# Placement of the last right-hand-operand split in the first unit's slot schedule of the Strassen-style projection

A Trainium2 kernel in Tile, reviewed for correctness before it was run.

## The reference

~~~python
import jax, jax.numpy as jnp
from jax import lax
import numpy as np
D_MODEL = 1024
BATCH = 1
SEQ = 2048
DEPTH = 1
D_MIX = 2 * D_MODEL
D_POOL = D_MIX // 2
D_MLSTM = D_MIX - D_POOL
POOL_WINDOWS = (2, 4, 8, 16)
N_POOL_GROUPS = len(POOL_WINDOWS)
POOL_GROUP_DIM = D_POOL // N_POOL_GROUPS
N_HEADS = 4
HEAD_DIM = D_MLSTM // N_HEADS
QKV_BLOCK = 4
N_QKV_BLOCKS = D_MLSTM // QKV_BLOCK
CONV_WIDTH = 5
CHUNK = 128
N_DIRS = 2
EPS = 1e-6
NEG_INF = -1e30
kernel_name = "hymba_pool_mlstm_bidir_block"
def rms_norm(x, g):
    xf = x.astype(jnp.float32)
    y = xf * lax.rsqrt(jnp.mean(xf * xf, axis=-1, keepdims=True) + EPS)
    return (y * g.astype(jnp.float32)).astype(x.dtype)
def window_mean_minus_self(u, w):
    S = u.shape[1]
    left = (w - 1) // 2
    right = w - 1 - left
    uf = u.astype(jnp.float32)
    cs = jnp.concatenate([jnp.zeros_like(uf[:, :1]), jnp.cumsum(uf, axis=1)], axis=1)
    t = np.arange(S)
    lo = np.maximum(t - left, 0)
    hi = np.minimum(t + right, S - 1)
    total = cs[:, hi + 1] - cs[:, lo]
    count = (hi - lo + 1).astype(np.float32)[None, :, None]
    return (total / count - uf).astype(u.dtype)
def pool_mixer(u, pool_w, pool_scale):
    B, S, _ = u.shape
    ug = u.reshape(B, S, N_POOL_GROUPS, POOL_GROUP_DIM)
    pooled = jnp.stack([window_mean_minus_self(ug[:, :, g], w) for g, w in enumerate(POOL_WINDOWS)], axis=2)
    mixed = jnp.einsum('bsgc,gcd->bsgd', pooled, pool_w).reshape(B, S, D_POOL)
    return mixed * pool_scale
def centred_depthwise_conv(u, w, b):
    K, C = w.shape
    pad = K // 2
    y = lax.conv_general_dilated(u, w[:, None, :].astype(u.dtype), window_strides=(1,),
                                 padding=[(pad, pad)], dimension_numbers=('NWC', 'WIO', 'NWC'),
                                 feature_group_count=C)
    return y + b
def headwise(u, w):
    B, S, _ = u.shape
    return jnp.einsum('bsni,nio->bsno', u.reshape(B, S, w.shape[0], w.shape[1]), w).reshape(B, S, -1)
def mlstm_chunkwise(q, k, v, log_i, log_f):
    B, H, S, d = q.shape
    nc = S // CHUNK
    def to_chunks(a):
        return jnp.moveaxis(a.reshape(B, H, nc, CHUNK, *a.shape[3:]), 2, 0)
    qc, kc, vc, ic, fc = map(to_chunks, (q, k, v, log_i, log_f))
    lower_tri = jnp.tril(jnp.ones((CHUNK, CHUNK), dtype=bool))
    def step(carry, xs):
        C, n, m = carry
        qj, kj, vj, ij, fj = xs
        b = jnp.cumsum(fj, axis=-1)
        log_inter = b + m[..., None]
        log_D = b[..., :, None] - b[..., None, :] + ij[..., None, :]
        log_D = jnp.where(lower_tri, log_D, NEG_INF)
        m_t = jnp.maximum(log_inter, jnp.max(log_D, axis=-1))
        inter_w = jnp.exp(log_inter - m_t)
        s = jnp.einsum('bhtd,bhsd->bhts', qj, kj) * jnp.exp(log_D - m_t[..., None])
        num = jnp.einsum('bhts,bhse->bhte', s, vj) + inter_w[..., None] * jnp.einsum('bhtd,bhde->bhte', qj, C)
        den = jnp.sum(s, axis=-1) + inter_w * jnp.einsum('bhtd,bhd->bht', qj, n)
        h = num / jnp.maximum(jnp.abs(den), jnp.exp(-m_t))[..., None]
        bL = b[..., -1]
        log_s = bL[..., None] - b + ij
        m_new = jnp.maximum(bL + m, jnp.max(log_s, axis=-1))
        decay = jnp.exp(bL + m - m_new)
        ws = jnp.exp(log_s - m_new[..., None])
        C_new = decay[..., None, None] * C + jnp.einsum('bhs,bhsd,bhse->bhde', ws, kj, vj)
        n_new = decay[..., None] * n + jnp.einsum('bhs,bhsd->bhd', ws, kj)
        return (C_new, n_new, m_new), h
    init = (jnp.zeros((B, H, d, d), jnp.float32), jnp.zeros((B, H, d), jnp.float32),
            jnp.zeros((B, H), jnp.float32))
    _, hs = lax.scan(step, init, (qc, kc, vc, ic, fc))
    return jnp.moveaxis(hs, 0, 2).reshape(B, H, S, d)
def mlstm_branch(u, conv_w, conv_b, w_q, w_k, w_v, w_gates, b_gates, mh_norm_w, skip_w):
    B, S, _ = u.shape
    c = jax.nn.silu(centred_depthwise_conv(u, conv_w, conv_b))
    q = headwise(c, w_q)
    k = headwise(c, w_k)
    v = headwise(u, w_v)
    qkv = jnp.concatenate([q, k, v], axis=-1).astype(jnp.float32)
    gates = jnp.einsum('bsc,ncg->nbsg', qkv, w_gates.astype(jnp.float32)) \
        + b_gates.astype(jnp.float32)[:, None, None, :]
    gates = jnp.transpose(gates, (0, 1, 3, 2))
    log_i = gates[:, :, :N_HEADS]
    log_f = jax.nn.log_sigmoid(gates[:, :, N_HEADS:])
    def heads(a):
        return a.reshape(B, S, N_HEADS, HEAD_DIM).transpose(0, 2, 1, 3).astype(jnp.float32)
    qh, kh, vh = heads(q), heads(k) * (HEAD_DIM ** -0.5), heads(v)
    h_fwd = mlstm_chunkwise(qh, kh, vh, log_i[0], log_f[0])
    h_bwd = jnp.flip(mlstm_chunkwise(jnp.flip(qh, 2), jnp.flip(kh, 2), jnp.flip(vh, 2),
                                     jnp.flip(log_i[1], -1), jnp.flip(log_f[1], -1)), 2)
    h = h_fwd + h_bwd
    mu = jnp.mean(h, axis=-1, keepdims=True)
    var = jnp.mean(jnp.square(h - mu), axis=-1, keepdims=True)
    h = (h - mu) * lax.rsqrt(var + EPS)
    h = h.transpose(0, 2, 1, 3).reshape(B, S, D_MLSTM)
    out = h * mh_norm_w.astype(jnp.float32) + skip_w.astype(jnp.float32) * c.astype(jnp.float32)
    return out.astype(u.dtype)
def setup_inputs(seed: int = 0) -> dict:
    key = jax.random.key(seed)
    ks = jax.random.split(key, 20)
    nrm = jax.random.normal
    f32 = jnp.float32
    x = nrm(ks[0], (BATCH, SEQ, D_MODEL), f32)
    norm_in_g = 1.0 + 0.1 * nrm(ks[1], (DEPTH, D_MODEL), f32)
    w_in = nrm(ks[2], (DEPTH, D_MODEL, 2 * D_MIX), f32) * D_MODEL ** -0.5
    pool_w = nrm(ks[3], (DEPTH, N_POOL_GROUPS, POOL_GROUP_DIM, POOL_GROUP_DIM), f32) * POOL_GROUP_DIM ** -0.5
    pool_scale = 1.0 + 0.1 * nrm(ks[4], (DEPTH, D_POOL), f32)
    conv_w = nrm(ks[5], (DEPTH, CONV_WIDTH, D_MLSTM), f32) * CONV_WIDTH ** -0.5
    conv_b = 0.01 * nrm(ks[6], (DEPTH, D_MLSTM), f32)
    w_q = nrm(ks[7], (DEPTH, N_QKV_BLOCKS, QKV_BLOCK, QKV_BLOCK), f32) * QKV_BLOCK ** -0.5
    w_k = nrm(ks[8], (DEPTH, N_QKV_BLOCKS, QKV_BLOCK, QKV_BLOCK), f32) * QKV_BLOCK ** -0.5
    w_v = nrm(ks[9], (DEPTH, N_QKV_BLOCKS, QKV_BLOCK, QKV_BLOCK), f32) * QKV_BLOCK ** -0.5
    w_gates = nrm(ks[10], (DEPTH, N_DIRS, 3 * D_MLSTM, 2 * N_HEADS), f32) * (3 * D_MLSTM) ** -0.5
    b_i = 0.1 * nrm(ks[11], (DEPTH, N_DIRS, N_HEADS), f32)
    b_f = jnp.linspace(3.0, 6.0, N_HEADS, dtype=f32) + 0.1 * nrm(ks[12], (DEPTH, N_DIRS, N_HEADS), f32)
    b_gates = jnp.concatenate([b_i, b_f], axis=-1)
    mh_norm_w = 1.0 + 0.1 * nrm(ks[13], (DEPTH, D_MLSTM), f32)
    skip_w = 1.0 + 0.1 * nrm(ks[14], (DEPTH, D_MLSTM), f32)
    w_out = nrm(ks[15], (DEPTH, D_MIX, D_MODEL), f32) * D_MIX ** -0.5
    norm_out_g = 1.0 + 0.1 * nrm(ks[16], (D_MODEL,), f32)
    return {"x": x, "norm_in_g": norm_in_g, "w_in": w_in, "pool_w": pool_w, "pool_scale": pool_scale,
            "conv_w": conv_w, "conv_b": conv_b, "w_q": w_q, "w_k": w_k, "w_v": w_v,
            "w_gates": w_gates, "b_gates": b_gates, "mh_norm_w": mh_norm_w, "skip_w": skip_w,
            "w_out": w_out, "norm_out_g": norm_out_g}
def reference(x, norm_in_g, w_in, pool_w, pool_scale, conv_w, conv_b, w_q, w_k, w_v,
              w_gates, b_gates, mh_norm_w, skip_w, w_out, norm_out_g):
    h = x
    for l in range(DEPTH):
        u = rms_norm(h, norm_in_g[l])
        proj = jnp.einsum('bsd,de->bse', u, w_in[l])
        pool_x, pool_z, m_x, m_z = jnp.split(proj, [D_POOL, 2 * D_POOL, 2 * D_POOL + D_MLSTM], axis=-1)
        y_pool = pool_mixer(pool_x, pool_w[l], pool_scale[l]) * jax.nn.silu(pool_z)
        y_m = mlstm_branch(m_x, conv_w[l], conv_b[l], w_q[l], w_k[l], w_v[l], w_gates[l],
                           b_gates[l], mh_norm_w[l], skip_w[l]) * jax.nn.silu(m_z)
        y = jnp.concatenate([y_pool.astype(h.dtype), y_m.astype(h.dtype)], axis=-1)
        h = h + jnp.einsum('bse,ed->bsd', y, w_out[l])
    return rms_norm(h, norm_out_g)
_drawn_inputs = setup_inputs
def setup_inputs(seed=0):
    import zlib
    import numpy as np
    out = dict(_drawn_inputs(seed))
    spreads = {}
    factors = {'conv_b': 4.176}
    for name, (base, spread) in spreads.items():
        noise = np.random.default_rng([zlib.crc32(name.encode()), seed]).standard_normal(out[name].shape)
        drawn = base * np.exp(spread * noise) if base else spread * noise
        out[name] = __import__('jax').numpy.asarray(drawn.astype(out[name].dtype))
    for name, factor in factors.items():
        out[name] = (out[name] * factor).astype(out[name].dtype)
    return out
~~~

## The kernel before

This version deadlocked:

~~~text
DeadlockException: Deadlock detected!
Tile wb_984 (needed by I-985, InstDMACopy from kernel.py::105) is waiting for a slot of tag 'wb' (without tag= or offset=, a tile's tag is its name) of pool 'ap' (bufs=8); all of that tag's slots are held by wb_554, wb_556, wb_558, wb_560, wb_704, wb_706, wb_708, wb_710.
If the tiles on a line above must be live at the same time, raise bufs= for their tag or give some of them another tag.
  line 1148, in kernel: with tile.TileContext(nc) as tc:
~~~

Parts that the change does not touch are left out, as marked.

~~~python
from contextlib import ExitStack
import numpy as np
import concourse.bass as bass
import concourse.tile as tile
from concourse import mybir
from concourse.masks import make_identity
from concourse._compat import with_exitstack
F32 = mybir.dt.float32
F32R = mybir.dt.float32r
AF = mybir.ActivationFunctionType
ALU = mybir.AluOpType
PSUM = bass.MemoryType.PSUM
DRAM = bass.MemoryType.DRAM
P = 128
S = 2048
D = 1024
KT = D // P
NB = 4
BT = S // NB
NH = 4
HD = 256
NC = S // P
E = HD + 2
EPS = 1e-6
BIG = 1e30
WINDOWS = (2, 4, 8, 16)
ENG = mybir.EngineType
FIRST = 7 * P
HALO = S // 2 - FIRST + 2
# ... lines 30 to 40 left out
EDGE, SPANS = edge_factors()
@with_exitstack
def hymba_block(ctx, tc, xT, x, w_in, wpxT, pool_w, bqT, bkT, bvT, bv, w_g, b_g, par, edge, w_out, g_out, out):
    nc = tc.nc
    def open_pool(stack, name, bufs=1, side="left", **kw):
        return stack.enter_context(tc.tile_pool(name=name, bufs=bufs, side=side, reuse_waits="tile", **kw))
    cpool = open_pool(ctx, "cpool")
    dram = ctx.enter_context(tc.tile_pool(name="dram", bufs=1, space=DRAM))
    wp_s = dram.tile([8, P, KT, P], F32, name="wp_s")
    kk_s = dram.tile([NH, P, NC, HD], F32, name="kk_s")
    v_s = dram.tile([NH, P, NC, E], F32, name="v_s")
    kkT_s = dram.tile([8, P, S], F32, name="kkT_s")
    cT_s = dram.tile([8, P, S], F32, name="cT_s")
    sz_s = dram.tile([8, P, S], F32, name="sz_s")
    yp_s = dram.tile([8, P, S], F32, name="yp_s")
    ym_s = dram.tile([8, P, S], F32, name="ym_s")
    g_s = dram.tile([2, P, P], F32, name="g_s")
    mv_s = dram.tile([8, P, 2, 16 + P], F32, name="mv_s")
    mt_s = dram.tile([8, P, HALO], F32, name="mt_s")
    o_s = dram.tile([S, D], F32, name="o_s")
    a_s = dram.tile([16, 4, P, 4, P], F32, name="a_s")
    ident = cpool.tile([P, P], F32, name="ident")
    make_identity(nc, ident)
    ones = cpool.tile([P, P], F32, name="ones")
    nc.vector.memset(ones, 1.0)
    mhalf = cpool.tile([P, 4], F32, name="mhalf")
    nc.vector.memset(mhalf, -0.5)
    par_sb = cpool.tile([P, 8, 10], F32, name="par_sb")
    nc.sync.dma_start(out=par_sb, in_=par)
    a_tok = cpool.tile([P, P], F32, name="a_tok")
    em_tok = cpool.tile([P, P], F32, name="em_tok")
    ws_tok = cpool.tile([P, P], F32, name="ws_tok")
    dec_bc = cpool.tile([P, P], F32, name="dec_bc")
    ob = open_pool(ctx, "ob", bufs=4)
    gap = open_pool(ctx, "gap")
    gacc = gap.tile([P, NC, 16], F32, name="gacc")
    bg = gap.tile([P, 16], F32, name="bg")
# ... lines 78 to 83 left out
    PRODUCTS = ("P1", "P5", "P6", "P2", "P7", "P3", "P4")
    kp = open_pool(ctx, "kp")
    uxt = kp.tile([P, 8, 16], F32, name="uxt")
    szt = kp.tile([P, 8, 8], F32, name="szt")
    ed = kp.tile([P, len(EDGE)], F32, name="ed")
# ... lines 89 to 102 left out
    def load_block(u, name, src):
        raw[u, name] = ap.tile([P, 4, P], F32, name="wb", bufs=8)
# ... lines 105 to 109 left out
    SUMS = ("P5", "P6", "P7", "P3")
# ... lines 111 to 113 left out
    def sum_a(u, k):
# ... lines 115 to 117 left out
        sums[k] = ap.tile([P, 4, P], F32, name="sum", bufs=3)
        nc.gpsimd.tensor_tensor(sums[k], x, y, op=op_)
        nc.sync.dma_start(out=kept(u, k), in_=sums[k])
    def load_operand(u, k):
        block = {"P1": (0, slice(0, 4)), "P2": (0, slice(4, 8)), "P4": (1, slice(4, 8))}.get(k)
        load_block(u, k, slabs(u)[block[0]][:, block[1]] if block else kept(u, k))
    def high_a(u, k):
        if (u, k) in raw:
            v = raw.pop((u, k))
        else:
            v = raw[u, {"P1": "11", "P2": "12", "P4": "22"}[k]] if k not in SUMS else sums[k]
        hi = ap.tile([P, 4, P], F32R, name="ah", bufs=4)
        nc.scalar.copy(hi, v)
        A[u, k] = (hi, v)
    def low_a(u, k):
        hi, v = A[u, k]
        lo = ap.tile([P, 4, P], F32R, name="al", bufs=4)
# ... lines 135 to 137 left out
    def snap(name, ps):
        snaps[name] = ap.tile([P, BT], F32, name=name)
        nc.scalar.copy(snaps[name], ps)
    def product(u, k, put, between):
        if k == "P1":
            banks["y"] = psp.tile([P, BT], F32, name="psy", bufs=2)
        bank = "x" if k == "P2" else "z" if k in ("P5", "P3") else "y"
        if k in ("P5", "P2"):
            banks[bank] = psp.tile([P, BT], F32, name=f"ps{bank}")
# ... lines 147 to 154 left out
        if k in ("P1", "P5", "P6"):
            pending.append(lambda: snap(k, ps))
        elif k == "P4":
            pending.append(lambda: put(1, 0, ps, None))
        else:
# ... lines 160 to 169 left out
    def load_x(pool, p, t):
        for kt in range(KT):
            xs[t, kt] = pool.tile([P, BT], F32, name=f"x{t}{kt}")
            nc.sync.dma_start(out=xs[t, kt], in_=xT[2 * p + t][:, kt, :])
    def squares(t, kt):
        sq = ob.tile([P, BT], F32, name="op")
        nc.scalar.activation(sq, xs[t, kt], AF.Square)
        if kt == 0:
            rn[t] = xq[t].tile([P, BT], F32, name=f"rn{t}")
# ... lines 179 to 181 left out
    def norm_sums(pool, t):
        ss = psg.tile([P, 512], F32, name="pg")
        for i in range(4):
            nc.tensor.matmul(ss[:, i:i + 1], lhsT=rn[t][:, i * P:(i + 1) * P], rhs=ones[:, 0:1], start=True, stop=True)
        rs[t] = pool.tile([P, 4], F32, name=f"rs{t}")
        nc.vector.tensor_scalar(rs[t], ss[:, 0:4], 1.0 / D, EPS, op0=ALU.mult, op1=ALU.add)
        nc.gpsimd.tensor_tensor(rs[t], rs[t], mhalf, op=ALU.pow)
    def norm_spread(t, bank=None):
        rb = psg.tile([P, BT], F32, name="pg") if bank is None else bank
# ... lines 191 to 200 left out
    def block(k, q):
        return xs[{"P7": 1, "P3": 1}.get(k, 0), q + (4 if k in ("P2", "P3", "P4") else 0)]
    def sum_b(k, eng):
        for q in range(4):
            x11, x12, x21, x22 = xs[0, q], xs[1, q], xs[0, 4 + q], xs[1, 4 + q]
            x, y = {"P5": (x12, x11), "P6": (x22, x11), "P7": (x22, x12), "P4": (x21, x11)}[k]
            eng.tensor_tensor(block(k, q), x, y, op=ALU.subtract)
    def high_b(k):
        hi = bpool[k].tile([P, 4, BT], F32R, name=f"bh{k}")
        lo = bpool[k].tile([P, 4, BT], F32R, name=f"bl{k}")
        for q in range(4):
            nc.scalar.copy(hi[:, q], block(k, q))
        B[k] = (hi, lo)
    def low_b(k):
        hi, lo = B[k]
        for q in range(4):
            nc.vector.tensor_tensor(lo[:, q], block(k, q), hi[:, q].bitcast(F32), op=ALU.subtract)
    PLANS = (
# ... lines 219 to 221 left out
    UNITS = 16
# ... lines 223 to 227 left out
    AHEAD = 3
    def fold():
        pws, wts = {}, {}
        pieces = [(g, kt) for g in range(4) for kt in range(0, KT, 2)]
        def load(g, kt):
            if kt == 0:
                pws[g] = fop.tile([P, 2, HD], F32, name="pw", bufs=2)
                nc.sync.dma_start(out=pws[g], in_=pool_w[g])
            wts[g, kt] = fop.tile([P, 2, 2 * P], F32, name="wt", bufs=AHEAD + 1)
            nc.sync.dma_start(out=wts[g, kt], in_=wpxT[g][:, :, kt * P:(kt + 2) * P])
        for t in range(-AHEAD, len(pieces)):
            if t + AHEAD < len(pieces):
                load(*pieces[t + AHEAD])
            if t >= 0:
                g, kt = pieces[t]
                wt, pw = wts.pop((g, kt)), pws[g]
                for e in range(2):
                    ps = psk.tile([P, 2, P], F32, name="hw")
# ... lines 246 to 248 left out
                    st = fop.tile([P, 2, P], F32, name="st", bufs=3)
# ... lines 250 to 254 left out
    def load_maps(p, i):
        mv = mvs[i] = hwp.tile([P, 2, 16 + P], F32, name="mv", bufs=4)
# ... lines 257 to 260 left out
        for name, src in (("k", bkT), ("v", bvT)):
            t[name] = hwp.tile([P, P], F32, name=f"bl{name}")
            nc.sync.dma_start(out=t[name], in_=src[i])
        wq = t["q"] = hwp.tile([P, P + 48], F32, name="blq")
# ... lines 265 to 267 left out
    def make_maps(i):
        mv, t = mvs[i], small.pop(i)
        wq = t["q"]
        pg = psg.tile([P, 512], F32, name="pg")
# ... lines 272 to 278 left out
    def new_mx(p, i):
        mx = mxs[i] = mxp.tile([P, (HALO if p else 2) + S // 2 + (2 if p else 0)], F32, name="mx", bufs=4)
# ... lines 281 to 287 left out
    def conv_first(p, i, a, n):
        m, o = n * P, at(p, a) - 2
        c = cs[i, a] = sp.tile([P, 4 * P], F32, name="c", bufs=2)
# ... lines 291 to 300 left out
    def headwise(p, i, a, n, v):
# ... lines 302 to 304 left out
        st = sp.tile([P, 4, 16 + P + 2], F32, name="tokst", bufs=3)
# ... lines 306 to 308 left out
        for e2 in range(0, n, 2):
            m = min(2, n - e2)
            ps = psk.tile([P, 2, 16 + P], F32, name="hw")
# ... lines 312 to 320 left out
    def keys_across(p, i, a, n):
        kk = toks.pop((i, a))
        ps = psk.tile([P, BT], F32, name="hw")
        for e in range(n):
            nc.tensor.transpose(ps[:, e * P:(e + 1) * P], kk[:, e, 16:16 + P], ident)
        kkT = sp.tile([P, BT], F32, name="kkTb", bufs=1)
        nc.scalar.copy(kkT[:, :n * P], ps[:, :n * P])
        nc.sync.dma_start(out=kkT_s[i][:, a:a + n * P], in_=kkT[:, :n * P])
    CHUNKS = (((0, 4), (4 * P, 3)), tuple((FIRST + 3 * n * P, 3) for n in range(3)))
# ... lines 330 to 345 left out
    def put_z(p, u):
        def put(e, t, ps, other):
            sz = ob.tile([P, BT], F32, name="op")
# ... lines 349 to 357 left out
    def put_p(p, u):
        i = u[1]
        got = []
        def begin():
            ux = zp.tile([P, W16 + S // 2 + W8], F32, name="ux", bufs=1)
            sz = zp.tile([P, W8 + S // 2], F32, name="sz", bufs=1)
# ... lines 364 to 384 left out
    def pool(p, u, got):
# ... lines 386 to 397 left out
        while n < win:
            span -= n
            nxt = zp.tile([P, S // 2 + 3 * W8], F32, name="win")
# ... lines 401 to 418 left out
    def gate_rows(gp):
        le = gp.tile([P, P], F32, name="le")
        ge = gp.tile([P, P], F32, name="ge")
# ... lines 422 to 425 left out
        fx = gp.tile([P, NC, 8], F32, name="fx")
        nc.vector.tensor_copy(fx, gacc[:, :, 8:])
        fx2 = fx.rearrange("p a b -> p (a b)")
        e = gp.tile([P, P], F32, name="e")
        nc.vector.scalar_tensor_tensor(e, in0=fx2, scalar=-1.0, in1=fx2, op0=ALU.mult, op1=ALU.max)
        nc.scalar.activation(e, e, AF.Exp, scale=-1.0)
        z = gp.tile([P, P], F32, name="z")
# ... lines 433 to 435 left out
        z2 = gp.tile([P, P], F32, name="z2")
        nc.vector.tensor_tensor(z2, z, z, op=ALU.mult)
        yield
        acc = gp.tile([P, P], F32, name="acc")
# ... lines 440 to 448 left out
        lf = gp.tile([P, NC, 8], F32, name="lf")
# ... lines 450 to 452 left out
        lfr = gp.tile([P, 2, NC, 4], F32, name="lfr")
        lir = gp.tile([P, 2, NC, 4], F32, name="lir")
# ... lines 455 to 463 left out
        pb = psg.tile([P, 512], F32, name="pg")
        nc.tensor.matmul(pb[:, :64], lhsT=le, rhs=lfr2[:, :64], start=True, stop=True)
        nc.tensor.matmul(pb[:, 64:P], lhsT=ge, rhs=lfr2[:, 64:], start=True, stop=True)
        b_tok = gp.tile([P, P], F32, name="b_tok")
# ... lines 468 to 470 left out
        pa = psg.tile([P, 512], F32, name="pg")
        nc.tensor.transpose(pa[:, :P], a_tok, ident)
        aT = gp.tile([P, P], F32, name="aT")
        nc.vector.tensor_copy(aT, pa[:, :P])
        gT = aT
        for n in (1, 2, 4, 8, 16, 32, 64):
            g2 = gp.tile([P, P], F32, name="g2", bufs=2)
# ... lines 478 to 484 left out
        la = gp.tile([P, 1], F32, name="la")
        nc.vector.reduce_max(la, aT, axis=mybir.AxisListType.X)
        yield
        pr = psg.tile([P, 512], F32, name="pg")
        nc.tensor.matmul(pr[:, 0:1], lhsT=lfr2, rhs=ones[:, 0:1], start=True, stop=True)
        ll = gp.tile([P, 1], F32, name="ll")
        nc.vector.tensor_copy(ll, pr[:, 0:1])
        rows = gp.tile([1, 2, P], F32, name="rows")
        yield
        pr = psg.tile([P, 512], F32, name="pg")
# ... lines 495 to 498 left out
        mrow = gp.tile([1, 2, NC + 1, 4], F32, name="mrow")
# ... lines 500 to 502 left out
        glr = gp.tile([1, 2, NC, 4], F32, name="glr")
# ... lines 504 to 509 left out
        mpr = gp.tile([1, 2, NC, 4], F32, name="mpr")
        nc.vector.tensor_copy(mpr, mrow[:, :, :NC, :])
        decr = gp.tile([1, 2, NC, 4], F32, name="decr")
# ... lines 513 to 516 left out
        pr = psg.tile([P, 512], F32, name="pg")
# ... lines 518 to 521 left out
        mg = gp.tile([P, 2], F32, name="mg")
        nc.vector.tensor_copy(mg, pr[:, P:P + 2])
        yield
        ngl = gp.tile([P, 1], F32, name="ngl")
        nc.vector.tensor_scalar(ngl, mg[:, 1:2], -1.0, None, op0=ALU.mult)
        gm = gp.tile([P, P], F32, name="gm")
        nc.vector.tensor_scalar(gm, gT, mg[:, 0:1], None, op0=ALU.max)
        nc.sync.dma_start(out=g_s[0], in_=gm)
        wr = gp.tile([P, P], F32, name="wr")
        nc.scalar.activation(wr, gm, AF.Exp, scale=-1.0, bias=mg[:, 0:1])
        nc.sync.dma_start(out=g_s[1], in_=wr)
        wsr = gp.tile([P, P], F32, name="wsr")
        nc.scalar.activation(wsr, aT, AF.Exp, bias=ngl)
        yield
        pr = psg.tile([P, 512], F32, name="pg")
# ... lines 537 to 547 left out
    SLOTS = len(PRODUCTS)
    LAST = 10
    E0 = UNITS * SLOTS
    puts = {}
    def order(U):
        return ("P1", "P2", "P5", "P6", "P7", "P3", "P4") if U == 0 else PRODUCTS
    def weights_of(g, what):
        U, k = divmod(g, SLOTS)
# ... lines 556 to 576 left out
        run_events(g, "pre")
        product(u, order(U)[k], puts[U], lambda q: run_events(g, q))
        if U == 0 and order(U)[k] == "P2":
            events.setdefault((5, "pre"), []).insert(0, pending.pop())
        run_events(g, "end")
    left = {}
    def open_m(p):
        nonlocal mxp, sp, hwp
        pm = left["m"] = ExitStack()
        hwp = open_pool(pm, "hwp", bufs=2)
        mxp = open_pool(pm, "mxp")
        sp = open_pool(pm, "sp")
    def open_z():
        nonlocal zp
        left["z"] = ExitStack()
        zp = open_pool(left["z"], "pp", bufs=2, side="right")
    def open_x(t):
        left["x", t] = ExitStack()
        xq[t] = open_pool(left["x", t], f"xq{t}")
    def fold_steps(n):
        for _ in range(n):
            next(folds, None)
    def start_gates():
        nonlocal psg
        pmp.close()
        left["g"] = ExitStack()
        gates["pool"] = open_pool(left["g"], "gp")
        psg = open_pool(left["g"], "psq", bufs=2, space=PSUM)
        gates["rows"] = gate_rows(gates["pool"])
    def gate_step():
        if "rows" in gates and next(gates["rows"], "end") == "end":
            del gates["rows"]
            left["g"].close()
    gates, pooled = {}, {}
    BEGIN = ([7 + 7 * n // 2 for n in range(16)],
             [14 + 7 * n // 3 for n in range(18)] + [55 + 7 * n // 3 for n in range(6)])
    for p, plan in enumerate(PLANS):
        G = p * UNITS * SLOTS
        ms = [n for n, u in enumerate(plan) if u[0] == "m"]
        chunks = [(i, *c) for i in range(8) for c in CHUNKS[p]]
        for s, c in zip(BEGIN[p], chunks):
            at_slot(G + s, "pre", conv_first, p, *c)
            at_slot(G + s + 1, "pre", conv, p, *c)
            at_slot(G + s + 2, "pre", conv_silu, p, *c)
            at_slot(G + s + 3, 2, headwise, p, *c, 0)
            at_slot(G + s + 4, 2, headwise, p, *c, 1)
            at_slot(G + s + 5, 2, keys_across, p, *c)
        for n, m in enumerate(ms):
            for e in range(2):
                at_slot(G + m * SLOTS + 5 + e, "pre", load_maps, p, 2 * n + e)
                if p == 0:
                    at_slot(G + m * SLOTS + 7 + e, "end", make_maps, 2 * n + e)
        at_slot(G + (4 + SLOTS if p else 5), "top", open_m, p)
        g = G + BEGIN[p][-1] + 7
        at_slot(g, "top", lambda: left["m"].close())
        if p == 0:
            at_slot(g, "top", open_x, 0)
        else:
            at_slot(g, "top", start_gates)
            for s in range(3):
                at_slot(g + s, 2, gate_step)
            for s in range(2 * E0 - LAST - 1 - g):
                at_slot(g + s, "end", gate_step)
        at_slot(G + plan.index(("p", 0)) * SLOTS + 4, "top", open_z)
        for n, u in enumerate(plan):
            if u[0] == "p":
                pooled[p, n] = put_p(p, u)
                steps_ = pool(p, u, pooled[p, n][1])
                for s, calls in enumerate(((1, 0, 1, 1), (2, 0, 1, 1), (1, 1, 2, 1), (1, 1, 2, 2))[u[1] // 2]):
                    for _ in range(calls):
                        at_slot(G + (n + 1) * SLOTS + s, "pre", next, steps_, None)
        if p == 0:
            at_slot(G + 14 * SLOTS + 4, "top", lambda: left["z"].close())
    at_slot(E0 - 42, "pre", lambda: load_x(xq[0], 1, 0))
    at_slot(E0 - 20, "top", open_x, 1)
    at_slot(E0 - 20, "pre", lambda: load_x(xq[1], 1, 1))
    for kt in range(KT):
        at_slot(E0 - 38 + kt, "pre", squares, 0, kt)
        at_slot(E0 - 28 + kt, "pre", scale_x, 0, kt)
        at_slot(E0 - 16 + kt // 2, "pre", squares, 1, kt)
        at_slot(E0 - 10 + kt // 2, "pre", scale_x, 1, kt)
    at_slot(E0 - 30, 2, lambda: norm_sums(xq[0], 0))
    at_slot(E0 - 30, "end", norm_spread, 0)
    at_slot(E0 - 12, 2, lambda: norm_sums(xq[1], 1))
    at_slot(E0 - 12, "end", norm_spread, 1)
    V, G = nc.vector, nc.gpsimd
    for s, what, *args in ((-6, high_b, "P1"), (-5, low_b, "P1"), (-5, sum_b, "P5", V), (-4, high_b, "P5"),
                           (-3, low_b, "P5"), (-3, sum_b, "P6", V), (-2, high_b, "P6"), (-1, low_b, "P6"),
                           (-1, high_b, "P2"), (-1, sum_b, "P7", V), (0, low_b, "P2"), (1, high_b, "P7"),
                           (1, sum_b, "P4", V), (2, low_b, "P7"), (3, high_b, "P3"), (3, low_b, "P3"),
                           (4, high_b, "P4"), (4, low_b, "P4")):
        at_slot(E0 + s, "pre", what, *args)
    def close_x():
        left["x", 1].close()
        left["x", 0].close()
    at_slot(E0 + 6, "top", close_x)
    events[5, "top"].insert(0, close_x)
    fos = ExitStack()
    fop = open_pool(fos, "fop", side="right")
    folds = fold()
    at_slot(8, "top", fos.close)
    def row(d, j, h):
        return j * 4 + h if d == 0 else 64 + (NC - 1 - j) * 4 + h
    def load_kv(pool, d, h, j, more=0):
        k = pool.tile([P, HD], F32, name="kk", bufs=2 + more)
        nc.sync.dma_start(out=k, in_=kk_s[h][:, j, :])
        v = pool.tile([P, E], F32, name="v", bufs=3 + more)
        nc.sync.dma_start(out=v, in_=v_s[h][:, j, :])
        return dict(k=k, v=v, r=row(d, j, h), pool=pool)
    def weigh_keys(t):
        t["kw"] = t["pool"].tile([P, HD], F32, name="kw")
        nc.scalar.activation(t["kw"], t["k"], AF.Copy, scale=ws_tok[:, t["r"]:t["r"] + 1])
    def update(t, prev, pool, name, bufs):
        ps = psu.tile([P, 2, 512], F32, name="upd")
        for m in range(2):
            ms = slice(m * P, (m + 1) * P)
            pe(nc.tensor.matmul(ps[:, m, :E], lhsT=t["kw"][:, ms], rhs=t["v"], start=True, stop=True))
        new = pool.tile([P, 2, E], F32, name=name, bufs=bufs)
        if prev is None:
            nc.vector.tensor_copy(new, ps[:, :, :E])
        else:
            r = t["r"]
            nc.vector.scalar_tensor_tensor(new, in0=prev, scalar=dec_bc[:, r:r + 1], in1=ps[:, :, :E],
                                           op0=ALU.mult, op1=ALU.add)
        return new
    cb, bkv = {}, {}
    def backward(h, j):
        cb[h, j - 1] = update(bkv.pop((h, j)), cb.get((h, j)), cbp, "cb", 16)
    firsts = [(0, j) for j in range(NC - 1, 0, -1)]
    bp = cbp = psu = None
    def open_back():
        nonlocal bp
        bp = open_pool(ctx, "bp", bufs=2)
        for f in firsts[:4]:
            bkv[f] = load_kv(bp, 1, *f, 2)
    def next_backward():
        if firsts:
            if len(firsts) > 4:
                bkv[firsts[4]] = load_kv(bp, 1, *firsts[4], 2)
            f = firsts.pop(0)
            if "kw" not in bkv[f]:
                weigh_keys(bkv[f])
            backward(*f)
            if firsts and firsts[0] in bkv:
                weigh_keys(bkv[firsts[0]])
    at_slot(2 * E0 - LAST - 1, "top", open_back)
    warm = psg.tile([P, 512], F32, name="pg")
    for i in range(28):
        nc.tensor.matmul(warm[:, :P], lhsT=ones, rhs=ones, start=True, stop=True)
    schedule = tc.manual_schedule(engines={ENG.PE, ENG.DVE, ENG.Activation, ENG.Pool})
    with schedule:
        open_x(0)
        open_x(1)
        load_x(xq[0], 0, 0)
        nc.sync.dma_start(out=bg, in_=b_g.partition_broadcast(P))
        nc.gpsimd.tensor_copy(gacc, bg[:, None, :].broadcast_to([P, NC, 16]))
        load_raw(unit(0))
        load_x(xq[1], 0, 1)
        fold_steps(AHEAD)
        def busy(n):
            idle = psk.tile([P, 2, P], F32, name="hw")
            for i in range(n):
                nc.tensor.matmul(idle[:, 0, :], lhsT=ones, rhs=ones, start=True, stop=True)
        for kt in range(KT):
            squares(0, kt)
        norm_sums(xq[0], 0)
        busy(2)
        norm_spread(0, psp.tile([P, BT], F32, name="psz"))
        busy(6)
        for kt in range(2):
            squares(1, kt)
        for g in range(4):
            begin_a(g)
        weights_of(0, high_a)
        scale_x(0, 0)
        scale_x(0, 1)
        weights_of(0, low_a)
        scale_x(0, 2)
        scale_x(0, 3)
        high_b("P1")
        low_b("P1")
        for kt in range(2, 6):
            squares(1, kt)
        weights_of(1, high_a)
        for kt in range(4, KT):
            scale_x(0, kt)
        high_b("P2")
        for kt in range(6, KT):
            squares(1, kt)
        weights_of(1, low_a)
        weights_of(2, high_a)
        at_slot(0, "end", norm_sums, xq[1], 1)
        at_slot(0, "end", low_b, "P2")
        at_slot(0, "end", fold_steps, 2)
        at_slot(0, "end", norm_spread, 1)
        for s, what, *args in (*((1, scale_x, 1, kt) for kt in range(4)), (1, sum_b, "P5", V),
                               (1, high_b, "P5"), (1, low_b, "P5"),
                               *((2, scale_x, 1, kt) for kt in range(4, KT)), (2, sum_b, "P6", V), (2, high_b, "P6"),
                               (2, low_b, "P6"), (3, sum_b, "P7", V), (3, high_b, "P7"), (3, low_b, "P7"),
                               (4, high_b, "P3"), (4, low_b, "P3"), (4, sum_b, "P4", V), (4, high_b, "P4"),
                               (5, low_b, "P4")):
            at_slot(s, "pre", what, *args)
        for s, n in enumerate((3, 2, 2, 2, 2, 2), 1):
            at_slot(s, "end", fold_steps, n)
        at_slot(2, "end", load_raw, unit(1))
        for g in range(2 * E0 - LAST):
            slot(g)
    left["z"].close()
    op = go = None
    cbp = open_pool(ctx, "cbp", bufs=16)
    wst = open_pool(ctx, "wst", bufs=3)
    psu = open_pool(ctx, "psu", space=PSUM)
    pso = open_pool(ctx, "pso", bufs=2, space=PSUM)
    weights, wo, chores = {}, {}, []
    def load_out(half, n, queue=nc.sync):
        staged = []
        def load(kt):
            k0 = half * D + kt * P
            staged.append(wst.tile([P, 512], F32, name="wost"))
            queue.dma_start(out=staged[-1], in_=w_out[k0:k0 + P, n * 512:(n + 1) * 512])
        def parts(kt):
            hi = wo[n].tile([P, 512], F32R, name=f"woh{kt}{n}")
            lo = wo[n].tile([P, 512], F32R, name=f"wol{kt}{n}")
            split(staged[kt], hi, lo, nc.vector)
            weights[half, n].append((hi, lo))
        weights[half, n] = []
        for i in range(10):
            if i < 8:
                chores.append(lambda kt=i: load(kt))
            if i > 1:
                chores.append(lambda kt=i - 2: parts(kt))
    ys = {}
    def load_y(half, j):
        js = slice(j * P, (j + 1) * P)
        y = yp.tile([P, 8, P], F32, name="y", bufs=1)
        nc.sync.dma_start(out=y, in_=(yp_s, ym_s)[half][:, :, js].rearrange("a p t -> p a t"))
        yh = yp.tile([P, 8, P], F32R, name="yh")
        yl = yp.tile([P, 8, P], F32R, name="yl")
        def part(k):
            ks = slice(k * 2, k * 2 + 2)
            split(y[:, ks], yh[:, ks], yl[:, ks], nc.vector)
        return dict(y=(yh, yl), left=[lambda k=k: part(k) for k in range(4)])
    def finish_y(y):
        while y["left"]:
            y["left"].pop(0)()
        return y["y"]
    def out_product(y, half, n, o, nxt, last):
        yh, yl = finish_y(y)
        ps = pso.tile([P, 512], F32, name="po")
        for kt in range(8):
            while len(weights[half, n]) <= kt:
                chores.pop(0)()
            hi, lo = weights[half, n][kt]
            for e, (l, r) in enumerate(((yh, hi), (yh, lo), (yl, hi))):
                pe(nc.tensor.matmul(ps, lhsT=l[:, kt, :], rhs=r, start=(kt == 0 and e == 0),
                                    stop=(kt == 7 and e == 2)))
            if kt == 7:
                nc.vector.tensor_tensor(o, ps, o, op=ALU.add)
            for _ in range(2 if half or last else 1):
                if chores:
                    chores.pop(0)()
            if kt in (2, 3, 4, 5):
                for key in nxt:
                    if key in ys and ys[key]["left"]:
                        ys[key]["left"].pop(0)()
                        break
            yield True
    done = []
    def fillers():
        first = [(0, 0), (0, 1), (1, 0), (1, 1)]
        tiles = [(n, j) for j in range(2, NC - 2) for n in range(2)]
        last = [(n, j + NC - 2) for n, j in first]
        pooled = [(0, *p) for p in first + tiles + last]
        pieces = pooled + [(1, *p) for p in first + [(n, j) for j in range(2, NC) for n in range(2)]]
        keys = [(half, j) for half, n, j in pieces]
        loads = {0: (0, 1), len(pooled) - 2: (1, 0), len(pooled) - 1: (1, 1)}
        os, ss = {}, {}
        def ahead(i):
            if i < len(pieces) and keys[i] not in ys and (pieces[i][0] == 0 or pieces[i][2] in done):
                ys[keys[i]] = load_y(*keys[i])
        for i, (half, n, j) in enumerate(pieces):
            if i in loads:
                load_out(*loads[i])
            while half and j not in done:
                yield False
            js, ns = slice(j * P, (j + 1) * P), slice(n * 512, (n + 1) * 512)
            for k in range(3):
                ahead(i + k)
            nxt = keys[i + 1:i + (3 if keys[i + 1:i + 2] == keys[i:i + 1] else 2)]
            if half == 0:
                o = ob.tile([P, 512], F32, name="op")
                nc.sync.dma_start(out=o, in_=x[js, ns])
                yield from out_product(ys[keys[i]], 0, n, o, nxt, i == len(pooled) - 1)
                nc.sync.dma_start(out=o_s[js, ns], in_=o)
                continue
            if n == 0:
                o = os[j] = op.tile([P, D], F32, name="o", bufs=3)
                nc.sync.dma_start(out=o, in_=o_s[js, :])
            o = os[j]
            yield from out_product(ys[keys[i]], 1, n, o[:, ns], nxt, False)
            if n == 0:
                ss[j] = op.tile([P, 2], F32, name="sso", bufs=4)
            sq = op.tile([P, 512], F32, name="sq", bufs=1)
            nc.scalar.activation(sq, o[:, ns], AF.Square, accum_out=ss[j][:, n:n + 1])
            if n:
                t = ss[j]
                nc.vector.tensor_scalar(t[:, 0:1], t[:, 0:1], 1.0 / D, EPS, op0=ALU.mult, op1=ALU.add)
                nc.vector.scalar_tensor_tensor(t[:, 0:1], in0=t[:, 1:2], scalar=1.0 / D, in1=t[:, 0:1],
                                               op0=ALU.mult, op1=ALU.add)
                nc.gpsimd.tensor_tensor(t[:, 0:1], t[:, 0:1], mhalf[:, :1], op=ALU.pow)
                for e in range(2):
                    es = slice(e * 512, (e + 1) * 512)
                    nc.vector.scalar_tensor_tensor(o[:, es], in0=o[:, es], scalar=t[:, 0:1], in1=go[:, es],
                                                   op0=ALU.mult, op1=ALU.mult)
                    nc.sync.dma_start(out=out[js, es], in_=o[:, es])
    parcels = fillers()
    def fill(n):
        for _ in range(n):
            if not next(parcels, None):
                break
    held = {}
    def load_step(h, j):
        hs = slice(2 * h, 2 * h + 2)
        if j % 2 == 0:
            ts = slice(j * P, (j + 2) * P)
            for name, src in (("kkT", kkT_s), ("cT", cT_s), ("sz", sz_s)):
                held[name] = fp.tile([P, 2, 2 * P], F32, name=name, bufs=2 if name == "kkT" else 3)
                nc.sync.dma_start(out=held[name], in_=src[hs, :, ts].rearrange("a p t -> p a t"))
        tj = slice((j % 2) * P, (j % 2 + 1) * P)
        kkT, cT, sz = (held[name][:, :, tj] for name in ("kkT", "cT", "sz"))
        r0, r1 = row(0, j, h), row(1, j, h)
        rr = slice(r0, r1 + 1, r1 - r0)
        gw = fp.tile([P, 2, 2, P], F32, name="gw")
        for n in range(2):
            nc.sync.dma_start(out=gw[:, n], in_=g_s[n, rr, :].partition_broadcast(P))
        dirs = [d for d in range(2) if j != (0, NC - 1)[d]]
        return dict(h=h, j=j, kv=load_kv(fp, 0, h, j), kkT=kkT, cT=cT, sz=sz, gw=gw, dirs=dirs,
                    ds=slice(dirs[0], dirs[-1] + 1), rr=rr, rs=(r0, r1))
    def mask(a):
        for d, (pat, cm) in enumerate(((1, -1), (-1, 1))):
            nc.gpsimd.affine_select(out=a["gw"][:, 0, d, :], in_=a["gw"][:, 0, d, :], compare_op=ALU.is_ge, fill=BIG,
                                    base=0, pattern=[[pat, P]], channel_multiplier=cm)
    def weigh(a, eng):
        ds, nd = a["ds"], len(a["dirs"])
        a["cw"] = tp.tile([P, 2, 2, P], F32, name="cw")
        eng.tensor_tensor(a["cw"][:, ds], a["cT"][:, None].broadcast_to([P, nd, 2, P]),
                          a["gw"][:, 1, ds, None, :].broadcast_to([P, nd, 2, P]), op=ALU.mult)
    def exponentials(a):
        a["dd"] = tp.tile([P, 2, P], F32, name="dd")
        for d, r in enumerate(a["rs"]):
            nc.scalar.activation(a["dd"][:, d, :], a["gw"][:, 0, d, :], AF.Exp, scale=-1.0, bias=a_tok[:, r:r + 1])
    def scores(a):
        sT = a["sT"] = pss.tile([P, 512], F32, name="sT")
        for m in range(2):
            pe(nc.tensor.matmul(sT[:, :P], lhsT=a["kkT"][:, m, :], rhs=a["cT"][:, m, :], start=(m == 0),
                                stop=(m == 1)))
    def weigh_scores(a):
        dd = a["dd"]
        nc.vector.tensor_tensor(dd, dd, a["sT"][:, None, :P].broadcast_to([P, 2, P]), op=ALU.mult)
    def numerators(a):
        num = a["num"] = psn.tile([P, 2, 512], F32, name="num")
        for d in range(2):
            pe(nc.tensor.matmul(num[:, d, :E], lhsT=a["dd"][:, d, :], rhs=a["kv"]["v"], start=True,
                                stop=d not in a["dirs"]))
        for d in a["dirs"][::-1]:
            state = cb.pop((a["h"], a["j"])) if d else a["cf"]
            for m in range(2):
                pe(nc.tensor.matmul(num[:, d, :E], lhsT=a["cw"][:, d, m, :], rhs=state[:, m, :],
                                    start=False, stop=(m == 1)))
    def denominators(a, part):
        num = a["num"]
        if part == 0:
            a["rn"] = tp.tile([P, 2], F32, name="rn")
            nc.vector.tensor_tensor(a["rn"], num[:, :, HD], em_tok[:, a["rr"]], op=ALU.max)
        elif part == 1:
            nc.vector.scalar_tensor_tensor(a["rn"], in0=num[:, :, HD], scalar=-1.0, in1=a["rn"], op0=ALU.mult,
                                           op1=ALU.max)
        else:
            nc.vector.reciprocal(a["rn"], a["rn"])
    def ratio0(a):
        a["hh"] = tp.tile([P, HD], F32, name="hh")
        nc.scalar.activation(a["hh"], a["num"][:, 0, :HD], AF.Copy, scale=a["rn"][:, 0:1])
    def ratio1(a):
        hh = a["hh"]
        nc.vector.scalar_tensor_tensor(hh, in0=a["num"][:, 1, :HD], scalar=a["rn"][:, 1:2], in1=hh, op0=ALU.mult,
                                       op1=ALU.add)
    def moments(a, part):
        if part == 0:
            a["st6"] = tp.tile([P, 6], F32, name="st6")
            nc.vector.bn_stats(a["st6"], a["hh"])
        elif part == 1:
            a["mv"] = tp.tile([P, 2], F32, name="mv")
            nc.vector.bn_aggr(a["mv"], a["st6"])
        elif part == 2:
            a["rstd"] = tp.tile([P, 2], F32, name="rstd")
            nc.vector.tensor_scalar(a["rstd"][:, 0:1], a["mv"][:, 1:2], EPS, None, op0=ALU.add)
        else:
            nc.gpsimd.tensor_tensor(a["rstd"][:, 0:1], a["rstd"][:, 0:1], mhalf[:, :1], op=ALU.pow)
    def normalise(a, part):
        hh, rstd = a["hh"], a["rstd"]
        if part == 0:
# ... lines 978 to 985 left out
    def transpose_step(a):
        a["py"] = pss.tile([P, 2, P], F32, name="py")
        for m in range(2):
            pe(nc.tensor.transpose(a["py"][:, m, :], a["hh"][:, m * P:(m + 1) * P], ident))
    def skip(a):
        a["yt"] = tp.tile([P, 2, P], F32, name="yt")
# ... lines 992 to 1006 left out
    FULL, POOLED = 53, 248
# ... lines 1008 to 1053 left out
    V, G = nc.vector, nc.gpsimd
# ... lines 1055 to 1097 left out
    def open_last():
        nonlocal op, go
        op = open_pool(ctx, "op", bufs=2, side="right")
        go = op.tile([P, D], F32, name="go", bufs=1)
# ... lines 1102 to 1137 left out
def kernel(**inputs):
# ... lines 1139 to 1142 left out
    for name, a in _layout(**{k: np.asarray(v) for k, v in inputs.items()}).items():
        a = np.ascontiguousarray(a)
        arrays[f"in_{name}"] = a
        args.append(nc.dram_tensor(f"in_{name}", a.shape, mybir.dt.from_np(a.dtype), kind="ExternalInput").ap())
    out = nc.dram_tensor("out_0", (S, D), F32, kind="ExternalOutput").ap()
# ... lines 1148 to 1152 left out
~~~

## The change

The first phase runs the seven products of unit 0 under a manual slot schedule that also normalises `x`, forms the operand sums in place and splits each operand into a high and a low float32r part. The change issues the low part of the P4 operand in slot 4, directly after its high part. All reads of the `x` tiles then precede slot 5, where the two `xq` pools are closed and the convolution pools open in their space. The P4 product runs in slot 6, so the operand is still ready ahead of its use.

~~~diff
--- before.py
+++ after.py
@@ -773,9 +773,9 @@
                                (1, high_b, "P5"), (1, low_b, "P5"),
                                *((2, scale_x, 1, kt) for kt in range(4, KT)), (2, sum_b, "P6", V), (2, high_b, "P6"),
                                (2, low_b, "P6"), (3, sum_b, "P7", V), (3, high_b, "P7"), (3, low_b, "P7"),
                                (4, high_b, "P3"), (4, low_b, "P3"), (4, sum_b, "P4", V), (4, high_b, "P4"),
-                               (5, low_b, "P4")):
+                               (4, low_b, "P4")):
             at_slot(s, "pre", what, *args)
         for s, n in enumerate((3, 2, 2, 2, 2, 2), 1):
             at_slot(s, "end", fold_steps, n)
         at_slot(2, "end", load_raw, unit(1))
~~~

## The check

The check is the build for the chip, then a run in the instruction-level simulator with its race detector on. The run must end, and the outputs must be finite and agree with the reference within bounds. The ways it can end:

A. it passes
B. a data race: two accesses to the same memory (SBUF, PSUM or DRAM) that nothing orders, a PSUM bank conflict among them
C. a semaphore race: a wait that different increments can meet, or an increment or clear that is not ordered with a wait and can change what the wait sees
D. deadlock or hang: instructions wait on each other for ever, whether the build finds the cycle, the simulator stops, or the run times out
E. NaN or inf turns up in an output or on the way
F. wrong values: finite, but they differ from the reference by more than the check allows
G. a read of memory that was never written or still holds another tile's data, or an access out of bounds
H. the build refuses the kernel: no space, an operand or instruction that the hardware rules do not allow, or a check of the builder such as low-precision accumulation
I. the chip stops the program with an error

## The review, before the run

**The old cycle.** `events[5, "top"].insert(0, close_x)` puts `close_x` ahead of `open_m` at the top of slot 5. In slot 5 "pre", the postponed P2 result comes first, through `events.setdefault((5, "pre"), []).insert(0, pending.pop())`. For an "m" unit this result should land in an `mx` tile of `mxp`. Adding PSUM to a snapshot makes it most likely DVE work.

By the visible shapes, `hwp` takes about 8 KiB and `mxp` follows it. The first `mx` (1026 floats, about 4 KiB) then lies about 8 to 12 KiB into the old `xq0`, over `x04` and `x05`. `low_b("P4")` reads `block("P4", q)`, which is `xs[0, q + 4]`, the same tiles. Before the change it stood behind the put on DVE. The put waited for the release of `x04`, and that release waited for a later instruction of the same in-order engine.

The report fits. Unit 0's four `wb` slots are free again, while units 1 and 2 hold all eight. That is how the tag looks if the engines stop near slot 5; the `wb` wait is a consequence.

**Remaining users of the closed pools.**
- `squares`, `norm_sums` and `norm_spread` for t=1 end in slot 0, and `scale_x` ends in slot 2.
- Sums and splits for P5, P6, P7 and P3 lie in slots 1 to 4, and those of P4 are now all in slot 4.
- Products read `B[k]` from `bpool`, not `xs`.

No visible access to `xq` remains at slot 5 or later in this phase. The second phase already has `(4, low_b, "P4")` with `close_x` at `E0 + 6`.

**New order in slot 4.** The sequence is ACT high P3, DVE low P3, DVE `sum_b("P4")`, ACT high P4, DVE low P4. Each dependency points backwards in program order, so the two engines cannot form a cycle. Tile supplies the cross-engine waits.

**In-place sums.** P4 overwrites `xs[0, 4+q]`. P2 used those tiles, and its low part finished in slot 0 "end". `xs[0, q]` holds the P6 sum by then, which P4 needs. P3 reads `xs[1, 4+q]`, which P4 does not touch. Values are unchanged.

**Operand tiles.** `bhP4` and `blP4` have no earlier reader in this phase. Their first reader on PE is product P4 in slot 6 (`order(0)` ends with P4). In the second phase the rewrite at `E0 + 4` follows the last P4 product at `E0 - 1`.

**PSUM.** P2's bank `x` is held from slot 1 to slot 5 and is next needed by unit 1's P2 in slot 10. The P1 snapshot is next rewritten around slot 8. The edit moves no matmul.

**wb slots.** Unit 1's blocks are last split for P4 (g=13), around slot 11 if the lead is two slots. The load that was stuck seems to be unit 3's, around slot 12. Eight slots suffice once the engines advance.

**Space and rules.** No tile, shape, dtype or pool changes. The earlier build traced the whole kernel and reached scheduling.

**Least trusted place.** A second cycle could hide behind the first, since the scheduler never got past about slot 5. Later pool closures look ordered: the last `keys_across` of phase 0 is in slot 64 and `left["m"]` closes in slot 66. The fold runs up to slot 6 and `fop` closes in slot 8.

The fold count also needs a look. The visible calls make 3+2+13 = 18 steps, and the loop has 19 iterations if each one yields. The yield lies in an omitted line. A lost last piece would leave part of `wp_s` unwritten. The edit does not touch this, and the omitted slot code may also drive it, so it stays a modest risk.

Chances: A 0.74, B 0.02, C 0.01, D 0.11, E 0.02, F 0.03, G 0.04, H 0.03, I 0.00.

Forecast: A

## The result

The version produced NaN or inf.

~~~text
NonfiniteError: wp_s_60 has 32768 nan elements, 50%
~~~

## The repair

A later version passed the same check. Against the failing version:

~~~diff
--- before.py
+++ after.py
@@ -770,19 +770,19 @@
         at_slot(0, "end", fold_steps, 2)
         at_slot(0, "end", norm_spread, 1)
         for s, what, *args in (*((1, scale_x, 1, kt) for kt in range(4)), (1, sum_b, "P5", V),
                                (1, high_b, "P5"), (1, low_b, "P5"),
                                *((2, scale_x, 1, kt) for kt in range(4, KT)), (2, sum_b, "P6", V), (2, high_b, "P6"),
                                (2, low_b, "P6"), (3, sum_b, "P7", V), (3, high_b, "P7"), (3, low_b, "P7"),
                                (4, high_b, "P3"), (4, low_b, "P3"), (4, sum_b, "P4", V), (4, high_b, "P4"),
                                (4, low_b, "P4")):
             at_slot(s, "pre", what, *args)
-        for s, n in enumerate((3, 2, 2, 2, 2, 2), 1):
+        for s, n in enumerate((3, 2, 2, 2, 2, 3), 1):
             at_slot(s, "end", fold_steps, n)
         at_slot(2, "end", load_raw, unit(1))
         for g in range(2 * E0 - LAST):
             slot(g)
     left["z"].close()
     op = go = None
     cbp = open_pool(ctx, "cbp", bufs=16)
     wst = open_pool(ctx, "wst", bufs=3)
     psu = open_pool(ctx, "psu", space=PSUM)
~~~

## Why

The fault is a step count in the fold schedule. It was already present before the change under review. `fold()` is a generator that multiplies `wpxT` by `pool_w` piece by piece into the DRAM tile `wp_s`. In the printed code it advances only through `fold_steps(n)`, which calls `next(folds, None)` n times.

**Steps needed.** `pieces` holds 4 groups times kt = 0, 2, 4, 6, which is 16 pieces. The loop `for t in range(-AHEAD, len(pieces))` with `AHEAD = 3` runs t = -3 to 15, which is 19 iterations. The yield stands in an omitted line. With one yield at the end of each iteration, 19 calls are needed.

**Steps given.** `fold_steps(AHEAD)` gives 3 and `at_slot(0, "end", fold_steps, 2)` gives 2. The tuple `(3, 2, 2, 2, 2, 2)` gives 13 over slots 1 to 6. The total is 18, so iterations t = -3 to 14 run and t = 15 does not. Its piece is `pieces[15]`, that is (3, 6): the last group, kt 6 and 7. No printed line drives the generator afterwards, and `at_slot(8, "top", fos.close)` closes its pool.

**The numbers in the message.** `wp_s` has 8 × 128 × 8 × 128 = 1,048,576 elements. Divided over 16 pieces and two values of `e`, each store is 32,768 elements, or `[P, 2, P]`. The lost piece leaves two such patches unwritten, one per `e`.

A weight load in `load_block` fills `ap.tile([P, 4, P], F32, name="wb", bufs=8)`, which is 65,536 elements. One patch is exactly half of that. With kt 6 and 7 unwritten, a block covering kt 4 to 7 of an affected row, such as the `slice(4, 8)` of P2, has 32,768 NaN elements, 50%. The percentage thus fits a block that was read; of the whole tile it would be about 3%. The simulator fills unwritten memory with NaN, so the missing store appears as a nonfinite read.

**What the change under review did.** Moving `low_b("P4")` to slot 4 does not touch the fold. The version before it stopped with the deadlock when it was built, so its fold was never simulated. With the move, the build went through and the older fault came to light.

**The repair.** The only changed line is `for s, n in enumerate((3, 2, 2, 2, 2, 3), 1):`. It adds a third step at the end of slot 6, giving 3 + 2 + 14 = 19. Piece (3, 6) is then computed and stored before `fop` closes at the top of slot 8. This is a cure: the missing data is produced, and no check is relaxed. The line `(4, low_b, "P4")` stands unchanged in the repair's context and has nothing to do with the NaN.

**Not settled.** The printed text does not show which load met the patch, which rows of `wp_s` it lies in, or where exactly the yield stands. The results show that 18 steps are too few and 19 suffice. Why the move of `low_b` removed the deadlock is shown only by outcome. The review's account of it, with the P2 result waiting on space still read by P4, fits but leans on omitted lines.

## On a chip

By the code it would do harm: the patches of `wp_s` are never written, so the weights of part of the last pooling group would be whatever that DRAM held, and the outputs would be wrong. The NaN itself comes from the simulator's fill of unwritten memory. No chip run is shown.

## The review in hindsight

The review found the fault and then let it go. It wrote "The visible calls make 3+2+13 = 18 steps, and the loop has 19 iterations if each one yields" and "A lost last piece would leave part of `wp_s` unwritten." It closed with "the omitted slot code may also drive it, so it stays a modest risk", gave E 0.02 and G 0.04, and forecast A.

What it assumed unchecked was that some unseen line would make up the missing step. The yield line was indeed omitted, so certainty was not available, but the printed code leaned one way. `fold_steps(AHEAD)` spends three steps on the three load-only iterations, which suggests that those iterations yield too. With a yield in every iteration, 18 calls cannot finish 19 of them. The explicit tuple of counts in front of `fos.close` at slot 8 looks like the whole budget, and `next(folds, None)` would report neither too few calls nor too many.

"The edit does not touch this" was true but no comfort. The previous version had stopped at the build, so no run shown had tested the fold's count. The review drew that very inference for a second deadlock and did not extend it to values.

Its judgement that the move would remove the deadlock matches the outcome.

## What to carry to other kernels

When a producer is a generator advanced by hand-placed `next(gen, None)` calls, add up the calls and compare them with the number it takes to finish all its iterations, lead-in included, given where it yields. A missing call drops the last piece without an error at the call.

After a deadlock at build is cured, treat the rest of the kernel as never run: counts and stores far from the edit may never have been tested. A count that comes out one short should drive the forecast unless a printed line makes it up.
